# A change to a kernel

A Trainium2 kernel in raw Bass. Each change is traced through the code before it is run; then its result is given, and at the end why.

## The inputs

From the reference program:

~~~python
D_MODEL = 1024
BATCH = 1
SEQ = 512
DEPTH = 2
DEC_BATCH = 8
DEC_SEQ = 8
PAST_LEN = 1024
PAGE_SIZE = 128
HEAD_DIM = 64
MIX_WIDTH = D_MODEL
H_A = (MIX_WIDTH // 2) // HEAD_DIM
D_A = H_A * HEAD_DIM
D_B = MIX_WIDTH - D_A
G_B = 8
DG_B = D_B // G_B
H_C = (MIX_WIDTH // 2) // HEAD_DIM
D_C = H_C * HEAD_DIM
D_D = MIX_WIDTH - D_C
CHUNK = 128
QBLOCK = 128
CONV_W = 3
D_FF = 4 * D_MODEL
N_EVEN = (DEPTH + 1) // 2
N_ODD = DEPTH // 2
EPS = 1e-6
FORGET_BIAS = 2.0
EVEN_WIDTHS = (D_A, D_A, D_A, H_A, D_B, D_B)
ODD_WIDTHS = (D_C, D_C, D_C, D_D, D_D, D_D)
kernel_name = "fox_sgu_stickbreak_shortconv_decoder_step"
~~~

The reference program's inputs, by name, type and shape:

~~~text
x_prompt: float32 [1, 512, 1024]
x_sample: float32 [8, 8, 1024]
cache_fox_k: float32 [1, 80, 128, 8, 64]
cache_fox_v: float32 [1, 80, 128, 8, 64]
cache_fox_logf: float32 [1, 80, 128, 8]
cache_sb_k: float32 [1, 80, 128, 8, 64]
cache_sb_v: float32 [1, 80, 128, 8, 64]
state_conv: float32 [1, 8, 2, 512]
page_table: int32 [8, 8]
g_mix: float32 [2, 1024]
g_mlp: float32 [2, 1024]
g_final: float32 [1024]
w_up: float32 [2, 1024, 4096]
w_down: float32 [2, 4096, 1024]
w_in_even: float32 [1, 1024, 2568]
b_forget: float32 [1, 8]
sgu_g: float32 [1, 512]
sgu_b: float32 [1, 512]
w_spatial: float32 [1, 8, 128, 128]
b_spatial: float32 [1, 8, 128]
w_out_even: float32 [1, 1024, 1024]
w_in_odd: float32 [1, 1024, 3072]
conv_w: float32 [1, 3, 512]
w_out_odd: float32 [1, 1024, 1024]
~~~

## The kernel

This version passes the check below. Parts that the changes do not touch are left out, as marked.

~~~python
import concourse.bass as bass
from concourse import mybir
from contextlib import ExitStack
def trunk(nc, x_prompt, x_sample, cache_fox_k, cache_fox_v, cache_fox_logf, cache_sb_k, cache_sb_v, state_conv,
          page_table, g_mix, g_mlp, g_final, w_up, w_down, w_in_even, b_forget, sgu_g, sgu_b, w_spatial,
          b_spatial, w_out_even, w_in_odd, conv_w, w_out_odd,
          y_prompt, y_sample, p_fox_k, p_fox_v, p_fox_logf, p_sb_k, p_sb_v, p_conv,
          s_fox_k, s_fox_v, s_fox_logf, s_sb_k, s_sb_v, s_conv, s_sgu_v):
    F32, F32R, I32 = mybir.dt.float32, mybir.dt.float32r, mybir.dt.int32
    ALU, ACT, AX = mybir.AluOpType, mybir.ActivationFunctionType, mybir.AxisListType
    ds = bass.ds
    P = 128
    NP = x_prompt.shape[1]
    NB, NT = x_sample.shape[0], x_sample.shape[1]
    NS = NB * NT
# ... lines 16 to 19 left out
    TT = NP // P
    NH, HD = cache_fox_k.shape[3], cache_fox_k.shape[4]
    DA = NH * HD
    CT = DA // P
    POOL = cache_fox_k.shape[1]
    PG = page_table.shape[1]
# ... lines 26 to 29 left out
    NEG = -1e30
    HT = NH * NT
# ... lines 32 to 39 left out
    with ctx:
# ... lines 41 to 57 left out
        R = place("R", [P, T], F32)
        SQS = place("SQS", [P, T], F32)
        TMP = place("TMP", [P, 2, T], F32)
        ident = place("ident", [P, P], F32)
        ones = place("ones", [P, P], F32)
        ones_r = place("ones_r", [P, P], F32R)
        upto = place("upto", [P, P], F32)
        after = place("after", [P, P], F32)
        after_r = place("after_r", [P, P], F32R)
        before = place("before", [P, P], F32)
# ... lines 68 to 70 left out
        seq_before = place("seq_before", [NS, NB, NT], F32)
        seq_neg_causal = place("seq_neg_causal", [NS, NB, NT], F32)
        seq_neg_strict = place("seq_neg_strict", [NS, NB, NT], F32)
# ... lines 74 to 77 left out
        pages = place("pages", [1, NB * PG], I32)
# ... lines 79 to 85 left out
        D_past = place("D_past", [P, NB, PG, NH], F32)
# ... lines 87 to 94 left out
        KR = place("KR", [P, 4, DA], F32)
# ... lines 96 to 119 left out
        KTS = place("KTS", [P, 2, 4 * P], F32)
# ... lines 121 to 126 left out
        SC = 5 * 2 * P
        S_ = place("S_", [P, SC], F32)
        l_addr = at[0]
        L_ = place("L_", [P, SC], F32)
        MD = place("MD", [P, TT, P], F32R, l_addr)
# ... lines 132 to 136 left out
        RD = place("RD", [P, NP], F32)
        SS = place("SS", [P, (PG + 1) * HT], F32)
        SL = place("SL", [P, (PG + 1) * HT], F32)
        QB = place("QB", [P, CT, NB, 2, NT], F32)
        NBI = place("NBI", [NS, NB, NH, NT], F32)
        SUF = place("SUF", [P, PG, HT], F32, at[0] - 2048)
        OS = place("OS", [P, CT, NS], F32)
        B = [ctx.enter_context(nc.psum_tensor(f"B{i}", [P, 512], F32)) for i in range(4)]
        B4 = ctx.enter_context(nc.psum_tensor("B4", [P, 512], F32))
        B5 = ctx.enter_context(nc.psum_tensor("B5", [P, 512], F32))
        B6 = ctx.enter_context(nc.psum_tensor("B6", [P, 512], F32))
        B7 = ctx.enter_context(nc.psum_tensor("B7", [P, 512], F32))
        B = B + [B4, B5, B6, B7]
        OFF = [0, 512, 1024, 896]
        WID = [NP - P * j for j in range(TT)]
        def sc_bank(j, lo, n):
            o = OFF[j] + lo
            return B[o // 512][:, o % 512:o % 512 + n]
        S = {}
# ... lines 156 to 169 left out
        for L in range(2):
            sems(f"nat_turned{L}", f"nat_dve{L}", f"nat_act{L}", *[f"k_in{L}_{i}" for i in range(4)], f"v_in{L}",
                 f"k_turned{L}", f"kt_copied{L}", f"v_used{L}", f"prompt_av{L}",
                 f"dec_out{L}", f"q_block{L}")
        sems("os_high", "os_low", "qk_high", "qk_low", "v_high", "v_low", "o_high", "o_low", "scores", "shifted", "probs", "p_high", "p_low", "dec_shifted", "dec_probs", "dec_av", "prompt_out",
# ... lines 175 to 194 left out
        cache_k = [cache_fox_k, cache_sb_k]
# ... lines 196 to 210 left out
        def _(sp):
            sp.dma_start(XN[:, 0:TT, :], x_prompt[0].rearrange("(i p) d -> p i d", p=P)).then_inc(S["x_in"], 16)
            sp.dma_start(XN[0:NS, TT, :], x_sample.rearrange("b t d -> (b t) d")).then_inc(S["x_in"], 16)
            sp.dma_start(pages[0:1, :], page_table.rearrange("(o a) b -> o (a b)", o=1)).then_inc(S["pt_in"], 16)
            sp.dma_start(vec_rows[0:2 * KT, :], g_mix.rearrange("l (k p) -> (l k) p", p=P)).then_inc(S["vec_in"], 16)
            sp.dma_start(vec_rows[2 * KT:4 * KT, :], g_mlp.rearrange("l (k p) -> (l k) p", p=P)).then_inc(S["vec_in"], 16)
            sp.dma_start(vec_rows[4 * KT:5 * KT, :], g_final.rearrange("(k p) -> k p", p=P)).then_inc(S["vec_in"], 16)
            sp.dma_start(vec_rows[5 * KT:n_vec, :], conv_w[0].rearrange("w (k p) -> (w k) p", p=P)).then_inc(S["vec_in"], 16)
            sp.dma_start(bf[:, :], b_forget[0:1, :].partition_broadcast(P)).then_inc(S["small_in"], 16)
            sp.wait_ge(S["pt_in"], 16)
            for q in range(NB * PG):
                v = sp.value_load(pages[0:1, q:q + 1], min_val=0, max_val=POOL - 1)
                sp.dma_start(lf_raw[q:q + 1, :, :], cache_fox_logf[0][ds(v, 1)]).then_inc(S["lfp_in"], 16)
            def load_weights(view, col0):
                def body(g, i, u, more):
                    sp.wait_ge(S["w_low"], g + 1)
                    sp.dma_start(WR[u][:, :, :], view[:, :, ds(i * P + col0, P)]).then_inc(S[f"w_loaded{u}"], 16)
                return body
            for L in range(2):
                if L == 0:
                    sp.dma_start(WF[:, :, :], in_v[0][:, :, FCOL:FCOL + NH]).then_inc(S["wf_in"], 16)
                unit_loop(sp, load_weights(in_v[L], 0), G_IN[L], 3 * CT)
                unit_loop(sp, load_weights(in_v[L], FCOL + (NH if L == 0 else 0)), G_IN[L] + 3 * CT, n_b[L])
                if L == 0:
                    sp.wait_ge(S["lf_suffixed"], 1)
                    sp.wait_ge(S["d_past"], 1)
                    sp.dma_start(WSN[:, :, :], w_spatial[0].rearrange("g t s -> t g s")).then_inc(S["sgu_in"], 16)
                    sp.dma_start(g_row[:, :], sgu_g[0:1, :].partition_broadcast(P)).then_inc(S["sgu_in"], 16)
                    sp.dma_start(b_row[:, :], sgu_b[0:1, :].partition_broadcast(P)).then_inc(S["sgu_in"], 16)
# ... lines 240 to 251 stand in the diff
                            sp.wait_ge(S["sgu_out"], 4)
                        if j == 0:
                            sp.wait_ge(S[f"v_used{L}"], s + 1)
                        sp.dma_start(VR[:, j, :], cache_v[L][0][ds(v, 1)].rearrange("o p h d -> (o p) (h d)")
# ... lines 256 to 264 stand in the diff
                    view = up_v[L] if kind == "up" else dn_v[L][grp]
                    unit_loop(sp, load_weights(view, grp * DM if kind == "up" else 0), g, KT)
                    g += KT
            sp.wait_ge(S["stored"], N_STORES * 16)
            sp.wait_ge(S["stored_kn"], 4 * 16)
        @block.gpsimd
        def _(pool):
            g = nc.gpsimd
            for t in (ident, neg_causal, neg_strict, seq_neg_causal, seq_neg_strict, step_rep):
                g.memset(t[:], 0.0)
            for t in (ones, upto, after, before, seq_upto, seq_before, seq_same):
# ... lines 276 to 326 left out
        def _(act):
            A = nc.scalar.activation
            nc.scalar.preload_act_table_set("natural_log_exp_and_others")
            act.sem_inc(S["evac_act"], 2)
            def cut_high(g, u, in_loop=True):
# ... lines 332 to 335 left out
                A(WH[u][:], WR[u][:], ACT.Copy).then_inc(S["w_high"], 1)
            def next_high(g, i, u, more, g0):
# ... lines 338 to 340 left out
                it = i - u if isinstance(i, int) else None
                act.wait_ge(S[f"w_loaded{1 - u}"], loads_after(g, u))
                act.wait_ge(S["unit_done"], g + 1)
                A(WH[1 - u][:], WR[1 - u][:], ACT.Copy).then_inc(S["w_high"], 1)
            def loads_after(g, u):
                return (g - u) * 8 + (16 if u == 0 else 32)
            def evac_in(tile_of):
                def body(g, i, u, more):
                    next_high(g, i, u, more, 0)
                    act.wait_ge(S["unit_done"], g + 2)
                    A(tile_of(i)[:, 0:TH], B[2 * u][:, 0:TH], ACT.Copy).then_inc(S["evac_act"], 1)
                return body
            def evac_sq(g, i, u, more):
                next_high(g, i, u, more, 0)
                act.wait_ge(S["evac_dve"], g + 3)
                A(TMP[:, u, :], X[:, ds(i, 1), :], ACT.Square).then_inc(S["evac_act"], 1)
# ... lines 357 to 359 left out
            def evac_up(L, grp):
                m0 = L * FG * KT + grp * KT
                def body(g, i, u, more):
# ... lines 363 to 369 left out
                    A(ffH[grp % 2][:, ds(i, 1), :], TMP[:, u, :], ACT.Copy).then_inc(S["ff_high"], 1)
                return body
            def norm(z):
                act.wait_ge(S["rms_mean"], z + 1)
                A(R[:], R[:], ACT.Ln).then_inc(S["rms_ln"], 1)
                act.wait_ge(S["rms_ln"], z + 1)
                A(R[:], R[:], ACT.Exp, scale=-0.5).then_inc(S["rms_scale"], 1)
                for k in range(KT):
                    act.wait_ge(S["normed"], z * KT + k + 1)
                    if z < 4:
                        A(HH[:, k, :], TMP[:, k % 2, :], ACT.Copy).then_inc(S["norm_high"], 1)
            for k in range(KT):
# ... lines 382 to 384 left out
                A(TMP[:, k % 2, :], X[:, k, :], ACT.Square).then_inc(S["x_squared"], 1)
# ... lines 386 to 388 left out
            A(WFH[:], WF[:], ACT.Copy).then_inc(S["wf_high"], 1)
            act.wait_ge(S["lf_turned"], 1)
            A(lf_pos[:].rearrange("p h b j -> p (h b j)"), B7[:, :], ACT.Copy).then_inc(S["lf_copied"], 1)
            for L in range(2):
# ... lines 393 to 396 left out
                if L == 0:
                    act.wait_ge(S["f_biased"], 1)
                    A(LF[:, 1], LF[:, 0], ACT.Abs).then_inc(S["f_abs"], 1)
                    act.wait_ge(S["f_abs"], 1)
                    A(LF[:, 2], LF[:, 1], ACT.Exp, scale=-1.0).then_inc(S["f_exp"], 1)
                    act.wait_ge(S["f_exp"], 1)
                    A(LF[:, 1], LF[:, 2], ACT.Ln, bias=1.0).then_inc(S["f_ln"], 1)
                for n, (kind, i) in enumerate(NAT[L]):
                    if n % 2 == 1:
                        act.wait_ge(S[f"nat_turned{L}"], n + 1)
                        rows = P if i < TT else NS
                        A(nat_dst(kind, i), B[n % 4][0:rows, :], ACT.Copy).then_inc(S[f"nat_act{L}"], 1)
                if L == 0:
                    act.wait_ge(S["ln_var"], 1)
                    rstd = small[:, 50:50 + TT + 1]
                    A(rstd, rstd, ACT.Ln).then_inc(S["ln_scale"], 1)
                    act.wait_ge(S["ln_scale"], 1)
                    A(rstd, rstd, ACT.Exp, scale=-0.5).then_inc(S["ln_scale"], 1)
                name = "sgu" if L == 0 else "conv"
                for c in range(CT):
                    act.wait_ge(S[f"{name}_out"], c + 1)
                    A(HH[:, CT + c, :], TMP[:, c % 2, :], ACT.Copy).then_inc(S[f"{name}_high"], 1)
                n_nat_act = len(NAT[L]) // 2
                n_nat_dve = len(NAT[L]) - n_nat_act
                act.wait_ge(S[f"nat_dve{L}"], n_nat_dve)
                act.wait_ge(S[f"q_block{L}"], 1)
                def stage_qk(it):
                    A(qH[:], PA[:, ds(it, 1), 0:NP].rearrange("p o t -> p (o t)"), ACT.Copy, scale=QS)
# ... lines 425 to 431 stand in the diff
                def prompt_high(s):
                    act.wait_ge(S["probs"], s + (NB * L + 1))
                    act.wait_ge(S[f"prompt_av{L}"], s + 1)
                    A(PH[:], S_[:], ACT.Copy).then_inc(S["p_high"], 1)
                def sample_exp(s):
                    act.wait_ge(S["dec_shifted"], s + (NB * L + 1))
                    A(SS[:], SS[:], ACT.Exp).then_inc(S["dec_probs"], 1)
                ex = PG * HT
                def step(s, it, e, more):
                    if e == 0:
                        act.wait_ge(S[f"prompt_av{L}"], s + 1)
                        A(vH[:], VN[:, 0:TT, ds(it * P, P)], ACT.Copy).then_inc(S["v_high"], 1)
# ... lines 444 to 500 stand in the diff
                stage_qk(0)
                for j in range(PG):
                    copy_page(0, j)
                with act.Fori(0, CT - 1) as it:
                    for e in range(2):
                        step(it * 2 + e, it, e, True)
                for e in range(2):
                    step(NB - 2 + e, CT - 1, e, e == 0)
                act.wait_ge(S[f"dec_out{L}"], NB + 1)
                A(HH[:, 0:CT, NP:T], OS[:], ACT.Copy).then_inc(S["os_high"], 1)
# ... lines 511 to 520 left out
        def _(dve):
# ... lines 522 to 524 left out
            def cut_low(g, u):
                dve.wait_ge(S["w_high"], g + 1)
                V.tensor_tensor(WL[u][:], WR[u][:], WH[u][:].bitcast(F32), ALU.subtract).then_inc(S["w_low"], 1)
# ... lines 528 to 536 left out
            def evac_add(squares):
                def body(g, i, u, more):
# ... lines 539 to 544 left out
                    if squares:
                        dve.wait_ge(S["evac_act"], g + 3)
                        V.tensor_tensor(SQS[:], SQS[:], TMP[:, u, :], ALU.add).then_inc(S["sum_step"], 1)
                return body
            def evac_up(L, grp):
                m0 = L * FG * KT + grp * KT
                def body(g, i, u, more):
                    next_low(g, u, more)
                    dve.wait_ge(S["evac_act"], g + 3)
                    V.tensor_tensor(TMP[:, u, :], TMP[:, u, :], TMP[:, u, :], ALU.mult).then_inc(S["relu_squared"], 1)
                    dve.wait_ge(S["ff_high"], i + (m0 + 1))
                    V.tensor_tensor(ffL[grp % 2][:, ds(i, 1), :], TMP[:, u, :].unsqueeze(1),
                                    ffH[grp % 2][:, ds(i, 1), :].bitcast(F32), ALU.subtract).then_inc(S["evac_dve"], 1)
                return body
            def norm(z):
# ... lines 560 to 565 left out
                def scale(k):
                    gain = vec[:, NORM_G[z] + k:NORM_G[z] + k + 1]
                    dst = TMP[:, k % 2, :] if z < 4 else Y[:, k, :]
                    V.scalar_tensor_tensor(dst, X[:, k, :], gain, R[:], ALU.mult, ALU.mult).then_inc(S["normed"], 1)
                scale(0)
                for k in range(KT):
# ... lines 572 to 575 left out
                    if z < 4:
                        dve.wait_ge(S["norm_high"], z * KT + k + 1)
                        V.tensor_tensor(HL[:, k, :], TMP[:, k % 2, :], HH[:, k, :].bitcast(F32), ALU.subtract).then_inc(S["norm_low"], 1)
            dve.wait_ge(S["consts"], 1)
            V.tensor_copy(ones_r[:], ones[:])
            V.tensor_copy(after_r[:], after[:]).then_inc(S["ones_r_set"], 1)
            dve.wait_ge(S["vec_turned"], 1)
            V.tensor_copy(vec[:], B[6][:, 0:n_vec]).then_inc(S["vec_set"], 1)
            for k in range(KT):
                dve.wait_ge(S["x_turned"], k + 1)
                V.tensor_copy(X[:, k, 0:NP], B[2 * (k % 2)][:, :])
                V.tensor_copy(X[:, k, NP:T], B[2 * (k % 2) + 1][:, 0:NS]).then_inc(S["x_copied"], 1)
# ... lines 588 to 607 left out
            for L in range(2):
# ... lines 609 to 625 left out
                if L == 0:
# ... lines 627 to 672 left out
                    for c in range(CT):
# ... lines 674 to 677 left out
                        V.tensor_tensor(t[:, NP:T].rearrange("p (b t) -> p b t", t=NT),
                                        B[5][:, c * NS:(c + 1) * NS].rearrange("p (b t) -> p b t", t=NT),
                                        bs_row[:, c, 0:NT].unsqueeze(1).broadcast_to([P, NB, NT]), ALU.add).then_inc(S["sgu_step"], 1)
                        dve.wait_ge(S["sgu_step"], c + 1)
                        V.tensor_tensor(t, t, PB[:, c, :], ALU.mult).then_inc(S["sgu_out"], 1)
                        dve.wait_ge(S["sgu_high"], c + 1)
                        V.tensor_tensor(HL[:, CT + c, :], t, HH[:, CT + c, :].bitcast(F32), ALU.subtract).then_inc(S["sgu_low"], 1)
                    n_branch = CT
                else:
# ... lines 687 to 702 left out
                    for c in range(CT):
                        t = TMP[:, c % 2, :]
                        tp, ts = t[:, 0:NP], t[:, NP:T].rearrange("p (b t) -> p b t", t=NT)
                        for j in range(NCV):
                            w = vec[:, CONV_V + j * CT + c:CONV_V + j * CT + c + 1]
                            up, us = UE[:, c, j:j + NP], SE[:, c, :, j:j + NT]
                            if j == 0:
                                V.tensor_scalar(tp, up, w, None, ALU.mult)
                                V.tensor_scalar(ts, us, w, None, ALU.mult).then_inc(S["conv_step"], 1)
                            else:
                                V.scalar_tensor_tensor(tp, up, w, tp, ALU.mult, ALU.add)
                                V.scalar_tensor_tensor(ts, us, w, ts, ALU.mult, ALU.add).then_inc(S["conv_step"], 1)
                            n_cv += 1
                            dve.wait_ge(S["conv_step"], n_cv)
                        V.tensor_tensor(t, t, PB[:, c, :], ALU.mult).then_inc(S["conv_out"], 1)
                        dve.wait_ge(S["conv_high"], c + 1)
                        V.tensor_tensor(HL[:, CT + c, :], t, HH[:, CT + c, :].bitcast(F32), ALU.subtract).then_inc(S["conv_low"], 1)
# ... lines 720 to 733 left out
                if L == 0:
                    for b in range(NB):
                        last = V.tensor_tensor(NBI[:, b, :, :], seq_neg_causal[:, b, :].unsqueeze(1).broadcast_to([NS, NH, NT]),
                                               Fn_neg[:].unsqueeze(2).broadcast_to([NS, NH, NT]), ALU.add)
                    last.then_inc(S["nbi_set"], 1)
                    dve.wait_ge(S["nbi_set"], 1)
                ex = PG * HT
                flat1 = lambda t: t.rearrange("p o t -> p (o t)")
                def stage_qk(it):
                    dve.wait_ge(S["qk_high"], it + (CT * L + 1))
                    V.scalar_tensor_tensor(qL[:], flat1(PA[:, ds(it, 1), 0:NP]), QS, qH[:].bitcast(F32), ALU.mult, ALU.subtract)
                    V.tensor_tensor(kL[:], flat1(PA[:, ds(it + CT, 1), 0:NP]), kH[:].bitcast(F32), ALU.subtract).then_inc(S["qk_low"], 1)
                def fox_bias(s):
                    dve.wait_ge(S["scores"], s + 1)
                    for j in range(TT):
                        f = F_neg[:, j, ds(s, 1)]
                        last = V.scalar_tensor_tensor(S_[:, OFF[j]:OFF[j] + P], sc_bank(j, 0, P), f, neg_causal[:], ALU.add, ALU.add)
# ... lines 751 to 767 stand in the diff
                    dve.wait_ge(S["max_turned"], s + 1)
                    V.tensor_reduce(small[:, 0:TT], B[3][:, :].rearrange("p (i k) -> p i k", k=P), AX.X, ALU.max).then_inc(S["max_rows"], 1)
                    dve.wait_ge(S["max_rows"], s + 1)
                    V.tensor_tensor(MD[:], ident[:].unsqueeze(1).broadcast_to([P, TT, P]),
                                    small[:, 0:TT].unsqueeze(2).broadcast_to([P, TT, P]), ALU.mult).then_inc(S["max_diag"], 1)
                    dve.wait_ge(S["dec_max_turned"], s + 1)
                    V.tensor_reduce(small[0:HT, 8:9], B4[0:HT, 0:P], AX.X, ALU.max).then_inc(S["dec_max_rows"], 1)
                    dve.wait_ge(S["dec_max_rows"], s + 1)
                    V.tensor_scalar(MDD[:], ident[0:HT, 0:HT], small[0:HT, 8:9], None, ALU.mult).then_inc(S["dec_max_diag"], 1)
                    dve.wait_ge(S["max_spread"], s + 1)
                    for j in range(TT):
                        sj = S_[:, OFF[j]:OFF[j] + WID[j]]
                        last = V.tensor_tensor(sj, sj, B[3][:, j * P:NP], ALU.subtract)
                    last.then_inc(S["shifted"], 1)
                    dve.wait_ge(S["dec_max_spread"], s + 1)
# ... lines 783 to 804 stand in the diff
                        last = V.scalar_tensor_tensor(S_[:, o:o + n], B[o // 512][:, 0:n], 0.0, L_[:, o:o + n], ALU.min, ALU.subtract)
                    last.then_inc(S["sb_min"], 1)
                    dve.wait_ge(S["sb_min"], s + 1)
                    for o in range(0, SC, 512):
                        n = min(512, SC - o)
                        last = V.scalar_tensor_tensor(L_[:, o:o + n], B[o // 512][:, 0:n], 0.0, L_[:, o:o + n], ALU.max, ALU.add)
                    last.then_inc(S["sb_ls"], 1)
                    dve.wait_ge(S["sb_ls"], s + 1)
                    for j in range(TT):
                        d, l = S_[:, OFF[j]:OFF[j] + P], L_[:, OFF[j]:OFF[j] + P]
# ... lines 815 to 841 stand in the diff
                    if L == 0:
                        V.reciprocal(RD[:], B[3][:, :]).then_inc(S["rden"], 1)
                        dve.wait_ge(S["rden"], s + 1)
                        V.tensor_tensor(OT[r, :], B4[r, :], RD[r, :], ALU.mult).then_inc(S["prompt_out"], 1)
                    else:
                        V.tensor_copy(OT[r, :], B4[r, :]).then_inc(S["prompt_out"], 1)
# ... lines 848 to 859 stand in the diff
                        dst = OS[rf, :, ds(s * NT, NT)]
                        if L == 0:
                            last = V.tensor_tensor(dst, src, RD[rf, 0:HT].rearrange("p (c h t) -> p c h t", h=2, t=NT)[:, :, f, :], ALU.mult)
                        else:
# ... lines 864 to 873 stand in the diff
                for e in range(2):
                    step(NB - 2 + e, CT - 1, e, e == 0)
                dve.wait_ge(S["os_high"], L + 1)
                V.tensor_tensor(HL[:, 0:CT, NP:T], OS[:], HH[:, 0:CT, NP:T].bitcast(F32), ALU.subtract).then_inc(S["os_low"], 1)
                unit_loop(dve, evac_add(True), G_OUT[L], KT)
                norm(1 + 2 * L)
# ... lines 880 to 891 left out
        def _(pe):
            M = nc.tensor.matmul
            TR = nc.tensor.transpose
            pe.sem_inc(S["unit_done"], 1)
            for L in range(2):
                pe.sem_inc(S[f"k_turned{L}"], 4)
                pe.sem_inc(S[f"v_used{L}"], 1)
                pe.sem_inc(S[f"prompt_av{L}"], 1)
                pe.sem_inc(S[f"dec_out{L}"], 1)
# ... lines 901 to 919 left out
            TR(B[6][:, 0:n_vec], vec_rows[:], ident[0:n_vec, 0:n_vec]).then_inc(S["vec_turned"], 1)
            pe.wait_ge(S["x_in"], 32)
            for k in range(KT):
# ... lines 923 to 926 left out
                TR(B[2 * (k % 2) + 1][:, 0:NS], XN[0:NS, TT, k * P:(k + 1) * P], ident[0:NS, 0:NS]).then_inc(S["x_turned"], 1)
# ... lines 928 to 935 left out
            M(B[7][:, :], ones[:], flat(lf_suf), start=False, stop=True).then_inc(S["lf_tail"], 1)
            for L in range(2):
# ... lines 938 to 961 left out
                if L == 0:
# ... lines 963 to 973 left out
                    M(B[4][0:NS, 0:GB * NT], step_rep[:].rearrange("p b t -> p (b t)"), WST[0:NT, :, 0:NT], start=True, stop=True).then_inc(S["rep_done"], 1)
# ... lines 975 to 985 left out
                else:
                    pe.wait_ge(S["state_in"], 16)
                    for c in range(CT):
                        last = TR(B[4][:, c * 2 * NB:(c + 1) * 2 * NB], prev_n[0:2 * NB, c * P:(c + 1) * P], ident[0:2 * NB, 0:2 * NB])
                    last.then_inc(S["state_turned"], 1)
                    pe.wait_ge(S["tail_set"], 1)
                    for c in range(CT):
                        last = TR(B[5][0:2 + 2 * NB, c * P:(c + 1) * P], tail[:, c, :], ident[:])
                    last.then_inc(S["tail_turned"], 1)
                pe.wait_ge(S[f"q_block{L}"], 2)
                if L == 0:
                    pe.wait_ge(S["sgu_low"], CT)
# ... lines 998 to 1005 stand in the diff
                        M(B7[:, j * HT + c * 2 * NT:j * HT + (c + 1) * 2 * NT], KTS[:, j % 2, c * P:(c + 1) * P],
                          QB[:, c, ds(s, 1), :, :].rearrange("p o h t -> p (o h t)"), start=True, stop=True)
                def page(s, j, first):
# ... lines 1009 to 1019 stand in the diff
                        page_scores(s, j)
                def prompt_scores(s, e, it):
# ... lines 1022 to 1070 stand in the diff
                        for j in range(TT):
                            for n, x in enumerate((PH, PL)):
                                M(B[3][:, j * P:NP], ones_r[:], x[:, OFF[j]:OFF[j] + WID[j]], start=(j == 0 and n == 0), stop=(j == TT - 1 and n == 1))
                    for j in range(TT):
# ... lines 1075 to 1084 stand in the diff
                        for j in range(PG):
                            last = M(av_s[:, o:o + 2 * NT], VR[:, j, c * P:(c + 1) * P], SS[:, j * HT + o:j * HT + o + 2 * NT], start=(j == 0), stop=False)
                        if c == CT - 1:
# ... lines 1088 to 1098 stand in the diff
                for e in range(2):
                    step(NB - 2 + e, CT - 1, e, e == 0)
                pe.wait_ge(S["o_low"], CT * (L + 1))
                pe.wait_ge(S["os_low"], L + 1)
                unit_loop(pe, unit(HH, HL), G_OUT[L], KT)
                rms(1 + 2 * L, "sum_step", (2 * L + 1) * KT)
                pe.wait_ge(S["norm_low"], (2 * L + 2) * KT)
# ... lines 1106 to 1116 left out
            for k in range(KT):
# ... lines 1118 to 1122 left out
                TR(B[2 * (k % 2) + 1][0:NS, 0:P], Y[:, k, NP:T], ident[:]).then_inc(S["y_turned"], 1)
# ... lines 1124 to 1145 left out
~~~

## The check

Each version is built for the chip and then run in the instruction-level simulator with its race detector on. The run must end, and the outputs must be finite and agree with the reference within bounds. A version can fail by a data race, a semaphore race, a deadlock, NaN or inf, wrong values, a read of memory that it has not written, or a refusal by the build. The simulator fills memory that was never written with NaN and refuses most reads of bytes that still belong to an earlier tile.

## Change 1, to the kernel above

~~~diff
--- before.py
+++ after.py
@@ -240,12 +240,12 @@
                     for g in range(GB):
                         sp.dma_start(bs_row[HD * (g % 2):HD * (g % 2) + HD, g // 2, :],
                                      b_spatial[0, g:g + 1, :].partition_broadcast(HD)).then_inc(S["sgu_in"], 16)
-                def load_pages(s, first_wait):
-                    for j in range(PG):
-                        v = sp.value_load(pages[0:1, ds(s * PG + j, 1)], min_val=0, max_val=POOL - 1)
-                        sp.wait_ge(S[f"k_turned{L}"], s * PG + (j + 1))
-                        sp.dma_start(KR[:, j % 4, :], cache_k[L][0][ds(v, 1)].rearrange("o p h d -> (o p) (h d)")
-                                     ).then_inc(S[f"k_in{L}_{j % 4}"], 16)
+                def load_k(s, j):
+                    v = sp.value_load(pages[0:1, ds(s * PG + j, 1)], min_val=0, max_val=POOL - 1)
+                    sp.wait_ge(S[f"k_turned{L}"], s * PG + (j + 1))
+                    sp.dma_start(KR[:, j % 4, :], cache_k[L][0][ds(v, 1)].rearrange("o p h d -> (o p) (h d)")
+                                 ).then_inc(S[f"k_in{L}_{j % 4}"], 16)
+                def load_v(s, first_wait):
                     for j in range(PG):
                         v = sp.value_load(pages[0:1, ds(s * PG + j, 1)], min_val=0, max_val=POOL - 1)
                         if j == 0 and first_wait:
@@ -256,9 +256,18 @@
                                      ).then_inc(S[f"v_in{L}"], 16)
                 for u in range(2):
                     load_weights(out_v[L], 0)(G_OUT[L] + u, u, u, True)
-                load_pages(0, L == 0)
-                with sp.Fori(1, NB) as s:
-                    load_pages(s, False)
+                for j in range(PG + 4):
+                    load_k(j // PG, j % PG)
+                load_v(0, L == 0)
+                with sp.Fori(1, NB - 1) as s:
+                    for j in range(4, PG):
+                        load_k(s, j)
+                    for j in range(4):
+                        load_k(s + 1, j)
+                    load_v(s, False)
+                for j in range(4, PG):
+                    load_k(NB - 1, j)
+                load_v(NB - 1, False)
                 unit_loop(sp, load_weights(out_v[L], 2 * P), G_OUT[L] + 2, KT - 2)
                 g = G_MLP[L]
                 for kind, grp in MLP_ORDER:
@@ -425,7 +434,7 @@
                     A(kH[:], PA[:, ds(it + CT, 1), 0:NP].rearrange("p o t -> p (o t)"), ACT.Copy).then_inc(S["qk_high"], 1)
                 def copy_page(s, j):
                     act.wait_ge(S[f"k_turned{L}"], s * PG + (j + 5))
-                    A(KTS[:, j % 2, :], B[5 + j % 2][:, :], ACT.Copy).then_inc(S[f"kt_copied{L}"], 1)
+                    A(KTS[:, j % 2, :], B[6 - j % 2][:, :], ACT.Copy).then_inc(S[f"kt_copied{L}"], 1)
                 def prompt_exp(s):
                     act.wait_ge(S["shifted"], s + (NB * L + 1))
                     A(S_[:], S_[:], ACT.Exp).then_inc(S["probs"], 1)
@@ -444,57 +453,46 @@
                     if e == 1 and more:
                         act.wait_ge(S["scores"], s + (NB * L + 1))
                         stage_qk(it + 1)
+                    def copy_pages(*js):
+                        for j in js if more else ():
+                            copy_page(s + 1, j)
                     if L == 0:
-                        for j in range(5 if more else 0):
-                            copy_page(s + 1, j)
+                        copy_pages(0, 1, 2)
                         prompt_exp(s)
-                        if more:
-                            copy_page(s + 1, 5)
+                        copy_pages(3)
                         prompt_high(s)
-                        if more:
-                            copy_page(s + 1, 6)
+                        copy_pages(4, 5)
                         sample_exp(s)
-                        if more:
-                            copy_page(s + 1, 7)
+                        copy_pages(6, 7)
                     else:
                         act.wait_ge(S["scores"], s + (NB * L + 1))
+                        for o in range(0, SC, 512):
+                            n = min(512, SC - o)
+                            last = A(L_[:, o:o + n], B[o // 512][:, 0:n], ACT.Abs)
+                        last.then_inc(S["sb_abs"], 1)
+                        act.wait_ge(S["sb_abs"], s + 1)
+                        A(L_[:], L_[:], ACT.Exp, scale=-1.0).then_inc(S["sb_exp"], 1)
+                        act.wait_ge(S["sb_exp"], s + 1)
+                        A(L_[:], L_[:], ACT.Ln, bias=1.0).then_inc(S["sb_ln"], 1)
+                        act.wait_ge(S["dec_av"], s + ((NB + 1) * L + 1))
                         A(SL[:, 0:ex], B7[:, :], ACT.Abs)
-                        A(SL[0:NS, ex:], B4[0:NS, HT:2 * HT], ACT.Abs).then_inc(S["dsb_abs"], 1)
+                        A(SL[0:NS, ex:], B5[0:NS, 0:HT], ACT.Abs).then_inc(S["dsb_abs"], 1)
                         act.wait_ge(S["dsb_abs"], s + 1)
                         A(SL[:, 0:ex], SL[:, 0:ex], ACT.Exp, scale=-1.0)
                         A(SL[0:NS, ex:], SL[0:NS, ex:], ACT.Exp, scale=-1.0).then_inc(S["dsb_exp"], 1)
                         act.wait_ge(S["dsb_exp"], s + 1)
                         A(SL[:, 0:ex], SL[:, 0:ex], ACT.Ln, bias=1.0)
                         A(SL[0:NS, ex:], SL[0:NS, ex:], ACT.Ln, bias=1.0).then_inc(S["dsb_ln"], 1)
-                        if more:
-                            copy_page(s + 1, 0)
-                        for o in range(0, SC, 512):
-                            n = min(512, SC - o)
-                            last = A(L_[:, o:o + n], B[o // 512][:, 0:n], ACT.Abs)
-                        last.then_inc(S["sb_abs"], 1)
-                        if more:
-                            copy_page(s + 1, 1)
-                        act.wait_ge(S["sb_abs"], s + 1)
-                        A(L_[:], L_[:], ACT.Exp, scale=-1.0).then_inc(S["sb_exp"], 1)
-                        if more:
-                            copy_page(s + 1, 2)
-                        act.wait_ge(S["sb_exp"], s + 1)
-                        A(L_[:], L_[:], ACT.Ln, bias=1.0).then_inc(S["sb_ln"], 1)
-                        if more:
-                            copy_page(s + 1, 3)
                         act.wait_ge(S["sb_sp"], s + 1)
                         act.wait_ge(S["prompt_av1"], s + 1)
                         A(PH[:], L_[:], ACT.Copy).then_inc(S["sp_high"], 1)
-                        if more:
-                            copy_page(s + 1, 4)
+                        copy_pages(0, 1)
+                        prompt_exp(s)
+                        copy_pages(2)
+                        prompt_high(s)
+                        copy_pages(3)
                         sample_exp(s)
-                        if more:
-                            copy_page(s + 1, 5)
-                            copy_page(s + 1, 6)
-                        prompt_exp(s)
-                        if more:
-                            copy_page(s + 1, 7)
-                        prompt_high(s)
+                        copy_pages(4, 5, 6, 7)
                     if e == 1:
                         act.wait_ge(S["prompt_out"], s + (NB * L + 1))
                         A(HH[:, ds(it, 1), 0:NP].rearrange("p o t -> p (o t)"), OT[:], ACT.Copy).then_inc(S["o_high"], 1)
@@ -751,17 +749,19 @@
                         if WID[j] > P:
                             last = V.tensor_scalar(S_[:, OFF[j] + P:OFF[j] + WID[j]], sc_bank(j, P, WID[j] - P), f, None, ALU.add)
                     last.then_inc(S["biased"], 1)
-                    V.memset(SS[NS:P, ex:], NEG)
-                    V.tensor_tensor(SS[:, 0:ex].rearrange("p (n t) -> p n t", t=NT), B7[:, :].rearrange("p (n t) -> p n t", t=NT),
-                                    D_past[:, ds(s, 1), :, :].rearrange("p o j h -> p (o j h)").unsqueeze(2).broadcast_to([P, PG * NH, NT]), ALU.add)
-                    V.tensor_tensor(SS[0:NS, ex:ex + HT], B[2][0:NS, 256:256 + HT], NBI[:, ds(s, 1), :, :].rearrange("p o h t -> p (o h t)"),
-                                    ALU.add).then_inc(S["dec_biased"], 1)
                     dve.wait_ge(S["biased"], s + 1)
                     V.tensor_tensor(MX[:], S_[:, P:NP], S_[:, OFF[1]:OFF[1] + WID[1]], ALU.max).then_inc(S["max_step"], 1)
                     for j in range(2, TT):
                         dve.wait_ge(S["max_step"], s * (TT - 1) + (j - 1))
                         m = MX[:, (j - 1) * P:]
                         V.tensor_tensor(m, m, S_[:, OFF[j]:OFF[j] + WID[j]], ALU.max).then_inc(S["max_step"], 1)
+                def fox_sample_bias(s):
+                    dve.wait_ge(S["dec_av"], s + 1)
+                    V.memset(SS[NS:P, ex:], NEG)
+                    V.tensor_tensor(SS[:, 0:ex].rearrange("p (n t) -> p n t", t=NT), B7[:, :].rearrange("p (n t) -> p n t", t=NT),
+                                    D_past[:, ds(s, 1), :, :].rearrange("p o j h -> p (o j h)").unsqueeze(2).broadcast_to([P, PG * NH, NT]), ALU.add)
+                    V.tensor_tensor(SS[0:NS, ex:ex + HT], B5[0:NS, 0:HT], NBI[:, ds(s, 1), :, :].rearrange("p o h t -> p (o h t)"),
+                                    ALU.add).then_inc(S["dec_biased"], 1)
                     dve.wait_ge(S["dec_biased"], s + 1)
                     V.tensor_reduce(RD[:, 0:HT], SS[:].rearrange("p (j n) -> p n j", n=HT), AX.X, ALU.max).then_inc(S["dec_max_part"], 1)
                 def fox_shift(s):
@@ -783,22 +783,6 @@
                     V.tensor_tensor(SS[:].rearrange("p (j n) -> p j n", n=HT), SS[:].rearrange("p (j n) -> p j n", n=HT),
                                     B4[:, P:P + HT].unsqueeze(1).broadcast_to([P, PG + 1, HT]), ALU.subtract).then_inc(S["dec_shifted"], 1)
                 def sb_weights(s):
-                    dve.wait_ge(S["dsb_ln"], s + 1)
-                    V.memset(SS[NS:P, ex:], NEG)
-                    V.scalar_tensor_tensor(SS[:, 0:ex], B7[:, :], 0.0, SL[:, 0:ex], ALU.min, ALU.subtract)
-                    V.scalar_tensor_tensor(SS[0:NS, ex:], B4[0:NS, HT:2 * HT], 0.0, SL[0:NS, ex:], ALU.min, ALU.subtract).then_inc(S["dsb_min"], 1)
-                    dve.wait_ge(S["dsb_min"], s + 1)
-                    V.scalar_tensor_tensor(SL[:, 0:ex], B7[:, :], 0.0, SL[:, 0:ex], ALU.max, ALU.add)
-                    V.scalar_tensor_tensor(SL[0:NS, ex:], B4[0:NS, HT:2 * HT], 0.0, SL[0:NS, ex:], ALU.max, ALU.add).then_inc(S["dsb_sp"], 1)
-                    dve.wait_ge(S["dsb_sp"], s + 1)
-                    h3 = lambda t: t[0:NS, ex:].rearrange("p (h t) -> p h t", t=NT)
-                    V.tensor_tensor(h3(SL), h3(SL), seq_before[:, ds(s, 1), :].broadcast_to([NS, NH, NT]), ALU.mult)
-                    V.tensor_tensor(h3(SS), h3(SS), seq_neg_strict[:, ds(s, 1), :].broadcast_to([NS, NH, NT]), ALU.add).then_inc(S["dsb_masked"], 1)
-                    dve.wait_ge(S["dsb_masked"], s + 1)
-                    V.tensor_copy(SUF[:, PG - 1, :], SL[:, ex:]).then_inc(S["dec_suffix"], 1)
-                    for j in range(PG - 2, -1, -1):
-                        dve.wait_ge(S["dec_suffix"], s * PG + (PG - 1 - j))
-                        V.tensor_tensor(SUF[:, j, :], SUF[:, j + 1, :], SL[:, (j + 1) * HT:(j + 2) * HT], ALU.add).then_inc(S["dec_suffix"], 1)
                     dve.wait_ge(S["sb_ln"], s + 1)
                     for o in range(0, SC, 512):
                         n = min(512, SC - o)
@@ -815,27 +799,43 @@
                         V.tensor_tensor(d, d, neg_strict[:], ALU.add)
                         last = V.tensor_tensor(l, l, before[:], ALU.mult)
                     last.then_inc(S["sb_sp"], 1)
-                    dve.wait_ge(S["dec_cum"], s + 1)
-                    V.tensor_tensor(SS[:, 0:ex], SS[:, 0:ex], B[3][:, :], ALU.subtract)
-                    V.tensor_tensor(SS[0:NS, ex:], SS[0:NS, ex:], B4[0:NS, 0:HT], ALU.subtract).then_inc(S["dec_shifted"], 1)
+                    dve.wait_ge(S["dsb_ln"], s + 1)
+                    V.memset(SS[NS:P, ex:], NEG)
+                    V.scalar_tensor_tensor(SS[:, 0:ex], B7[:, :], 0.0, SL[:, 0:ex], ALU.min, ALU.subtract)
+                    V.scalar_tensor_tensor(SS[0:NS, ex:], B5[0:NS, 0:HT], 0.0, SL[0:NS, ex:], ALU.min, ALU.subtract).then_inc(S["dsb_min"], 1)
+                    dve.wait_ge(S["dsb_min"], s + 1)
+                    V.scalar_tensor_tensor(SL[:, 0:ex], B7[:, :], 0.0, SL[:, 0:ex], ALU.max, ALU.add)
+                    V.scalar_tensor_tensor(SL[0:NS, ex:], B5[0:NS, 0:HT], 0.0, SL[0:NS, ex:], ALU.max, ALU.add).then_inc(S["dsb_sp"], 1)
                     dve.wait_ge(S["sp_high"], s + 1)
                     V.tensor_tensor(PL[:], L_[:], PH[:].bitcast(F32), ALU.subtract).then_inc(S["sp_low"], 1)
+                    dve.wait_ge(S["dsb_sp"], s + 1)
+                    h3 = lambda t: t[0:NS, ex:].rearrange("p (h t) -> p h t", t=NT)
+                    V.tensor_tensor(h3(SL), h3(SL), seq_before[:, ds(s, 1), :].broadcast_to([NS, NH, NT]), ALU.mult)
+                    V.tensor_tensor(h3(SS), h3(SS), seq_neg_strict[:, ds(s, 1), :].broadcast_to([NS, NH, NT]), ALU.add).then_inc(S["dsb_masked"], 1)
+                    dve.wait_ge(S["dsb_masked"], s + 1)
+                    V.tensor_copy(SUF[:, PG - 1, :], SL[:, ex:]).then_inc(S["dec_suffix"], 1)
+                    for j in range(PG - 2, -1, -1):
+                        dve.wait_ge(S["dec_suffix"], s * PG + (PG - 1 - j))
+                        V.tensor_tensor(SUF[:, j, :], SUF[:, j + 1, :], SL[:, (j + 1) * HT:(j + 2) * HT], ALU.add).then_inc(S["dec_suffix"], 1)
                     dve.wait_ge(S["cum"], s + 1)
                     for o in range(0, SC, 512):
                         n = min(512, SC - o)
                         last = V.tensor_tensor(S_[:, o:o + n], S_[:, o:o + n], B[o // 512][:, 0:n], ALU.subtract)
                     last.then_inc(S["shifted"], 1)
+                    dve.wait_ge(S["dec_cum"], s + 1)
+                    V.tensor_tensor(SS[:, 0:ex], SS[:, 0:ex], B[3][:, :], ALU.subtract)
+                    V.tensor_tensor(SS[0:NS, ex:], SS[0:NS, ex:], B4[0:NS, 0:HT], ALU.subtract).then_inc(S["dec_shifted"], 1)
                 def step(s, it, e, more):
                     r = slice(HD * e, HD * e + HD)
+                    if L == 0:
+                        fox_shift(s)
+                    else:
+                        sb_weights(s)
                     if e == 0:
                         dve.wait_ge(S["v_high"], it + (CT * L + 1))
                         V.tensor_tensor(vL[:], VN[:, 0:TT, ds(it * P, P)], vH[:].bitcast(F32), ALU.subtract).then_inc(S["v_low"], 1)
                     if e == 1 and more:
                         stage_qk(it + 1)
-                    if L == 0:
-                        fox_shift(s)
-                    else:
-                        sb_weights(s)
                     dve.wait_ge(S["p_high"], s + (NB * L + 1))
                     V.tensor_tensor(PL[:], S_[:], PH[:].bitcast(F32), ALU.subtract).then_inc(S["p_low"], 1)
                     dve.wait_ge(S[f"prompt_av{L}"], s + 2)
@@ -848,12 +848,14 @@
                     if e == 1:
                         dve.wait_ge(S["o_high"], it + (CT * L + 1))
                         V.tensor_tensor(flat1(HL[:, ds(it, 1), 0:NP]), OT[:], flat1(HH[:, ds(it, 1), 0:NP]).bitcast(F32), ALU.subtract).then_inc(S["o_low"], 1)
-                    dve.wait_ge(S["dec_av"], s + (NB * L + 1))
+                    if L == 0 and more:
+                        fox_bias(s + 1)
+                    dve.wait_ge(S["dec_av"], s + ((NB + 1) * L + 2))
                     if L == 0:
                         dve.wait_ge(S["prompt_out"], s + 1)
-                        V.reciprocal(RD[:, 0:HT], B[2][:, 320:320 + HT]).then_inc(S["dec_rden"], 1)
+                        V.reciprocal(RD[:, 0:HT], B5[:, 2 * HT:3 * HT]).then_inc(S["dec_rden"], 1)
                         dve.wait_ge(S["dec_rden"], s + 1)
-                    av = B[2][:, 384:384 + HT] if L == 0 else B[3][:, 0:HT]
+                    av = B5[:, HT:2 * HT]
                     for f in range(2):
                         rf = slice(HD * f, HD * f + HD)
                         src = av[rf].rearrange("p (c h t) -> p c h t", h=2, t=NT)[:, :, f, :]
@@ -864,10 +866,11 @@
                             last = V.tensor_copy(dst, src)
                     last.then_inc(S[f"dec_out{L}"], 1)
                     if L == 0 and more:
-                        fox_bias(s + 1)
+                        fox_sample_bias(s + 1)
                 stage_qk(0)
                 if L == 0:
                     fox_bias(0)
+                    fox_sample_bias(0)
                 with dve.Fori(0, CT - 1) as it:
                     for e in range(2):
                         step(it * 2 + e, it, e, True)
@@ -998,8 +1001,7 @@
                 else:
                     pe.wait_ge(S["conv_low"], CT)
                 ex = PG * HT
-                new_s = B[2][0:NS, 256:256 + HT] if L == 0 else B4[0:NS, HT:2 * HT]
-                av_s = B[2][:, 384:384 + HT] if L == 0 else B[3][:, 0:HT]
+                new_s, av_s, den_s = B5[0:NS, 0:HT], B5[:, HT:2 * HT], B5[:, 2 * HT:3 * HT]
                 def page_scores(s, j):
                     pe.wait_ge(S[f"kt_copied{L}"], s * PG + (j + 1))
                     for c in range(CT):
@@ -1009,11 +1011,11 @@
                     pe.wait_ge(S[f"k_in{L}_{j % 4}"], s * (16 * PG // 4) + 16 * (j // 4 + 1))
                     if j >= 2:
                         pe.wait_ge(S[f"kt_copied{L}"], s * PG + (j - 1))
-                    for c in range(CT):
-                        last = TR(B[5 + j % 2][:, c * P:(c + 1) * P], KR[:, j % 4, c * P:(c + 1) * P], ident[:])
-                    last.then_inc(S[f"k_turned{L}"], 1)
                     if j == 1 and not first:
                         pe.wait_ge(S["dec_biased" if L == 0 else "dsb_sp"], s)
+                    for c in range(CT):
+                        last = TR(B[6 - j % 2][:, c * P:(c + 1) * P], KR[:, j % 4, c * P:(c + 1) * P], ident[:])
+                    last.then_inc(S[f"k_turned{L}"], 1)
                     if j >= 1:
                         page_scores(s, j - 1)
                     if j == PG - 1:
@@ -1022,49 +1024,50 @@
                     r = slice(HD * e, HD * e + HD)
                     if e == 0:
                         pe.wait_ge(S["qk_low"], it + (CT * L + 1))
-                    for j in (0, 1, 3, 2):
-                        if j == 2:
-                            pe.wait_ge(S[f"dec_out{L}"], s + 1)
+                    for j in range(TT):
                         for n, (a, b) in enumerate(((kH, qH), (kH, qL), (kL, qH))):
-                            M(sc_bank(j, 0, WID[j]), a[r, j * P:(j + 1) * P], b[r, j * P:NP], start=(n == 0), stop=(n == 2))
+                            last = M(sc_bank(j, 0, WID[j]), a[r, j * P:(j + 1) * P], b[r, j * P:NP], start=(n == 0), stop=(n == 2))
+                    last.then_inc(S["scores"], 1)
+                def new_scores(s):
                     for c in range(CT):
                         last = M(new_s[:, c * 2 * NT:(c + 1) * 2 * NT], PA[:, CT + c, NP:T],
                                  QB[:, c, ds(s, 1), :, :].rearrange("p o h t -> p (o h t)"), start=True, stop=True)
-                    last.then_inc(S["scores"], 1)
+                    return last
                 def step(s, it, e, more):
-                    for j in range(3 if more else 0):
-                        page(s + 1, j, False)
+                    def pages_after(*js):
+                        for j in js if more else ():
+                            page(s + 1, j, False)
                     if L == 0:
                         pe.wait_ge(S["max_step"], s * (TT - 1) + (TT - 1))
                         for i in range(TT):
                             src = S_[:, 0:P] if i == 0 else MX[:, (i - 1) * P:i * P]
                             last = TR(B[3][:, i * P:(i + 1) * P], src, ident[:])
                         last.then_inc(S["max_turned"], 1)
+                        pages_after(0)
+                        pe.wait_ge(S["max_diag"], s + 1)
+                        M(B[3][:, :], ones_r[:], MD[:].rearrange("p i q -> p (i q)"), start=True, stop=True).then_inc(S["max_spread"], 1)
+                        pages_after(1)
                         pe.wait_ge(S["dec_max_part"], s + 1)
                         TR(B4[:, 0:P], RD[:, 0:P], ident[:]).then_inc(S["dec_max_turned"], 1)
-                    else:
-                        pe.wait_ge(S["dec_suffix"], s * PG + PG)
-                        M(B[3][:, :], after[:], SL[:, 0:ex], start=True, stop=False)
-                        M(B[3][:, :], ones[:], SUF[:].rearrange("p j n -> p (j n)"), start=False, stop=True)
-                        M(B4[0:NS, 0:HT], after[0:NS, 0:NS], SL[0:NS, ex:ex + HT], start=True, stop=True).then_inc(S["dec_cum"], 1)
-                    for j in range(3, 5 if more else 0):
-                        page(s + 1, j, False)
-                    if L == 0:
-                        pe.wait_ge(S["max_diag"], s + 1)
-                        M(B[3][:, :], ones_r[:], MD[:].rearrange("p i q -> p (i q)"), start=True, stop=True).then_inc(S["max_spread"], 1)
+                        pages_after(2, 3)
                         pe.wait_ge(S["dec_max_diag"], s + 1)
                         M(B4[:, P:P + HT], ones_r[0:HT, :], MDD[:], start=True, stop=True).then_inc(S["dec_max_spread"], 1)
+                        pages_after(4, 5, 6, 7)
                     else:
                         pe.wait_ge(S["sp_low"], s + 1)
-                        for j in (0, 1, 3, 2):
+                        for j in range(TT):
                             for jj in range(j, TT):
                                 d = (jj - j) * P
                                 for n, x in enumerate((PH, PL)):
                                     last = M(sc_bank(j, d, WID[jj]), (after_r if jj == j else ones_r)[:], x[:, OFF[jj]:OFF[jj] + WID[jj]],
                                              start=(jj == j and n == 0), stop=(jj == TT - 1 and n == 1))
                         last.then_inc(S["cum"], 1)
-                    for j in range(5, PG if more else 0):
-                        page(s + 1, j, False)
+                        pages_after(0, 1)
+                        pe.wait_ge(S["dec_suffix"], s * PG + PG)
+                        M(B[3][:, :], after[:], SL[:, 0:ex], start=True, stop=False)
+                        M(B[3][:, :], ones[:], SUF[:].rearrange("p j n -> p (j n)"), start=False, stop=True)
+                        M(B4[0:NS, 0:HT], after[0:NS, 0:NS], SL[0:NS, ex:ex + HT], start=True, stop=True).then_inc(S["dec_cum"], 1)
+                        pages_after(2, 3, 4, 5, 6, 7)
                     pe.wait_ge(S["v_low"], it + (CT * L + 1))
                     pe.wait_ge(S["p_low"], s + (NB * L + 1))
                     if L == 0:
@@ -1075,10 +1078,13 @@
                         for n, (a, b) in enumerate(((vH, PH), (vH, PL), (vL, PH))):
                             last = M(B4[:, j * P:NP], a[:, j, :], b[:, OFF[j]:OFF[j] + WID[j]], start=(j == 0 and n == 0), stop=(j == TT - 1 and n == 2))
                     last.then_inc(S[f"prompt_av{L}"], 1)
+                    if more:
+                        prompt_scores(s + 1, 1 - e, it + e)
+                        new_scores(s + 1)
                     pe.wait_ge(S["dec_probs"], s + (NB * L + 1))
                     if L == 0:
                         for j in range(PG + 1):
-                            M(B[2][:, 320:320 + HT], ones[:], SS[:, j * HT:(j + 1) * HT], start=(j == 0), stop=(j == PG))
+                            M(den_s, ones[:], SS[:, j * HT:(j + 1) * HT], start=(j == 0), stop=(j == PG))
                     pe.wait_ge(S[f"v_in{L}"], s * (16 * PG) + 16 * PG)
                     for c in range(CT):
                         o = c * 2 * NT
@@ -1088,11 +1094,10 @@
                             last.then_inc(S[f"v_used{L}"], 1)
                         last = M(av_s[:, o:o + 2 * NT], VN[0:NS, TT, c * P:(c + 1) * P], SS[0:NS, ex + o:ex + o + 2 * NT], start=False, stop=True)
                     last.then_inc(S["dec_av"], 1)
-                    if more:
-                        prompt_scores(s + 1, 1 - e, it + e)
                 for j in range(PG):
                     page(0, j, True)
                 prompt_scores(0, 0, 0)
+                new_scores(0).then_inc(S["dec_av"], 1)
                 with pe.Fori(0, CT - 1) as it:
                     for e in range(2):
                         step(it * 2 + e, it, e, True)
~~~

### Trace

1. The hunks in diff order.
 - SP: K loads run four pages ahead of V loads (KR slots j%4, `k_in`, `v_in`).
 - ACT `copy_page`: even pages now use B6, odd pages B5.
 - ACT `step`: page copies regrouped. In L=1 the prompt chain goes first, then a `dec_av` wait, then sample Abs from B7 and B5.
 - DVE: `fox_sample_bias` split out and reading B5. `sb_weights` reordered. `fox_bias(s + 1)` moved before the `dec_av` wait. AV and denominator read from B5.
 - PE: `new_s`, `av_s`, `den_s` in B5 columns 0:64, 64:128, 128:192. The `dec_biased`/`dsb_sp` wait moves before the transpose. The `dec_out` wait goes. `prompt_scores` and `new_scores` precede the sample AV. One extra `dec_av` increment comes from `new_scores(0)`.

2. Do the SP loads deadlock? PG=8, NB=8. `k_turned` starts at 4. The prologue's twelfth load (s=1, j=3) waits for 12, so eight turned pages: PE's `page(0, 0..7)`, which need no V. Trip s=1 loads pages (1,4..7) at counts 13..16, met by pages (1,0..3). It then loads (2,0..3) at 17..20, met by (1,4..7) in PE step 0. `load_v(1)` waits `v_used` 2, given by PE step 0, which has V(0) already. The last trip, s=6, prefetches (7,0..3), and the epilogue finishes (7,4..7) and V(7). Each `k_in` semaphore has one load in flight, since slot reuse waits for the turn. It runs through.

3. `dec_av` counts. In L0, `new_scores(0)` gives 1 and step s gives s+2. `fox_sample_bias(s)` waits s+1 and the AV read waits s+2. L0 ends at 9. In L1, `new_scores(0)` gives 10 and step s gives s+11. ACT waits s+10 and DVE s+11. All match.

4. Is B5 overwritten too early? `page(s+1, 1)` waits `dec_biased` or `dsb_sp` at s+1 before transposing into B5. Those increments sit on the DVE instruction that reads new_s(s), and that instruction follows `dec_out` of step s-1 in the strict FIFO. Page 7 also uses B5, and `page_scores(s+1, 7)` waits for its copy before `new_scores(s+1)` writes. For s=7 no page runs, but PE waits `dec_probs`, which lies after the new_s read. PE writes are guarded.

5. Do starts in B5 destroy sums? `new_scores` has four closed groups, then the denominator group of nine, then four AV groups, each closed before the next start. The Trainium skill's PSUM page says a start clears bits in the bank and quadrants, not data, so finished columns survive.

6. B0..B2 without the `dec_out` wait: AV no longer lives in B2. L0 score reads end before `max_step`, which PE waits for. In L1 the `cum` reads precede `shifted`, `probs`, `p_high`, `p_low`, and PE waits `p_low`. In B1, columns 0:384 (j=1) close before 384:512 (j=3) start.

7. B3 and B4. In L0 the B3 transpose waits `max_step` of `fox_bias(s)`, which follows `prompt_out(s-1)` on DVE. The B4 transpose waits `dec_max_part`, later still. In L1 `dec_cum` waits `dec_suffix`, after the previous B4 read; the prompt AV waits `p_low`, after `dec_shifted`. Ordered.

8. L0 deadlock check. PE turns 0, spreads the max, turns 1 (needs `dec_biased`, already given), does the sample transpose, turns 2 and 3, and spreads the sample max. Page 3 needs copies 0..2, and ACT makes exactly these before `prompt_exp`. Copies 3, 4, 5 need `shifted`/`probs` only, and 6, 7 follow `dec_shifted`, whose spread precedes page 4. No cycle.

9. L1 deadlock check. The ACT sample chain waits `dec_av` of the previous step, which PE gives independently. DVE gives `sb_sp`, `dsb_sp`, `sp_low`. PE does `cum`, pages 0 and 1 (ACT copies 0 and 1 after PH), then `dec_cum`. ACT then meets `shifted`, and `sample_exp` meets `dec_shifted` before copies 4..7. No cycle.

10. Operand rewrites. ACT's `stage_qk(it+1)` waits the current odd head's `scores`; PE's next even-head scores wait `qk_low`. ACT rewrites SL only after PE's `dec_av`, so past `dec_cum`'s reads. PH is rewritten after `shifted`, hence after `cum`. The MX address is left out; DVE rewrites it after `max_turned`. RD is rewritten after its DVE reads.

11. Who reads B5 together in L=1? After step s-1, ACT in step s runs `act.wait_ge(S["dec_av"], s + ((NB + 1) * L + 1))`, a B7 Abs, then `A(SL[0:NS, ex:], B5[0:NS, 0:HT], ACT.Abs)`. DVE, still in step s-1, waits `dec_av` at (s-1)+11 = s+10, the same value, and copies `av = B5[:, HT:2 * HT]`. For s=1 both wait for 11. ACT touches partitions 0..63; DVE's first copy, f=0, touches 0..63 as well, so bank and quadrants coincide though columns differ.

12. Does another wait order the two? ACT's earlier waits in step s are `scores`, `sb_abs`, `sb_exp`. `scores` is now incremented before PE's sample AV. Step s-1's `prompt_out` wait precedes `dec_out` on DVE. ACT waits for `dec_out` only after the loop. DVE's `dsb_ln` wait comes after its copy and orders the other direction only for later reads. The removed PE wait on `dec_out` formerly put the previous copy before `scores`. Nothing replaces it.

13. Is read against read harmless? The Trainium skill's PSUM page says ScalarE and VectorE reads of one bank and quadrant at once raise a collision and can return wrong data, even at disjoint columns. Usual timing may separate them, as ACT has three wide activations and a 512-column Abs first, but no semaphore does.

14. Weighing: waits, counts, groups and addresses close elsewhere. The unordered ACT/DVE reads of B5 from L=1 step 1 remain, the only fault found. Whether the detector counts two reads of one bank is the open point. The forecast is a PSUM bank conflict, with a pass quite possible.

Verdict before the run: it fails with a data race (chance of passing: 46 in 100).

### Result

The version failed with a data race.

~~~text
PsumBankConflict: PSUM bank conflict (core 0): DVE READ(B5) and the earlier Activation READ(B5) both use PSUM bank 5, partitions 0-31, and nothing orders them: the earlier instruction is Activation instruction #486 and engine DVE is only synchronized with Activation instructions through #477.
Prior Instruction I-4459 : ACT Activation out=[dt.float32@SL_131_set+512:[[576, 64], [1, 64]]] in=[dt.float32@B5_set:[[512, 64], [1, 64]], 0, 1, 0] func=ActivationFunctionType.Abs  update:S[dsb_abs]++1
Current Instruction I-6505 : DVE TensorCopy out=[dt.float32@OS_135_set:R[DVE_tmp_6506][[256, 64], [64, 4], [1, 8]]] in=[dt.float32@B5_set+64:[[512, 64], [16, 4], [1, 8]]] 
~~~

## Trying a fix

Steps 11 to 13 found this fault. The message's Activation Abs reads B5 columns 0:64 (update dsb_abs); its DVE TensorCopy reads B5 from column 64, the L=1 `av` copy. A repair must put the previous step's `dec_out1` before that Abs.

~~~diff
--- before.py
+++ after.py
@@ -476,4 +476,5 @@
                         A(L_[:], L_[:], ACT.Ln, bias=1.0).then_inc(S["sb_ln"], 1)
                         act.wait_ge(S["dec_av"], s + ((NB + 1) * L + 1))
+                        act.wait_ge(S[f"dec_out{L}"], s + 1)
                         A(SL[:, 0:ex], B7[:, :], ACT.Abs)
                         A(SL[0:NS, ex:], B5[0:NS, 0:HT], ACT.Abs).then_inc(S["dsb_abs"], 1)
~~~

`dec_out1` starts at 1 and DVE's step s brings it to s+2, so a wait for s+1 covers both copies of step s-1. No cycle follows: those copies need only `dec_av` and ACT work of step s-1. The next increment follows `dec_probs` of step s, hence the wait, so no semaphore race. The prompt chain keeps its place ahead. What remains is a second fault hidden behind this first report. Chance of passing: 84 in 100.

The patched version passed the check.

The run confirms that the added wait orders the pair and that no second fault lay behind it in the simulator; the patched version was not run on a chip. It cures the fault. It gives up the overlap of the B7 `Abs` with the copies, and the wait could stand one line lower, before the B5 `Abs`. "A repair must put the previous step's `dec_out1` before that Abs" is too strict: keeping the second layer's AV in B3, as before the change, would also separate the two reads; that was not run.

## Why change 1 failed

ScalarE and VectorE may not read one bank and quadrant at once, disjoint columns included; the rule is in the Trainium skill's PSUM page. By that page an overlap on a chip raises an error and can return wrong data.

Before the change these lines were protected twice: in the second layer AV lay in B3 and the new scores in B4, and PE waited for the previous copies before it released `scores`.

The trace in hindsight. The forecast was right; steps 11 to 13 decided it. Step 12 has an incomplete list: "ACT's earlier waits in step s are `scores`, `sb_abs`, `sb_exp`". Even heads also wait `prompt_av1` at s+1. That increment comes before the `dec_out` copies, so the conclusion stands. Step 8's "Copies 3, 4, 5 need `shifted`/`probs` only" omits `prompt_av` at s+1 in `prompt_high`, which the previous step has already given. The result settles step 14's doubt: the detector does count two reads of one bank. The patched version's pass supports the closures on deadlock and counts in the simulator.

To carry over. When results are moved into one PSUM bank or a wait is dropped, check that semaphores order each pair of accesses by different engines to the same bank and quadrant, TensorE's writes, reads against reads and disjoint columns included.
